# RWKV-7 chunk kernel: the 32×32 triangular inverses go to their matmul layouts by on-chip VectorE block transposes instead of DRAM round trips

A Trainium2 kernel in Tile, reviewed for correctness before it was run.

## The reference

~~~python
import jax, jax.numpy as jnp
from jax import lax
import numpy as np
D_MODEL = 1024
BATCH = 1
SEQ = 2048
DEPTH = 1
MIX_WIDTH = D_MODEL
HG_WIDTH = MIX_WIDTH // 2
HG_HEAD_DIM = 128
HG_HEADS = HG_WIDTH // HG_HEAD_DIM
HG_CHUNK = 64
RW_WIDTH = MIX_WIDTH - HG_WIDTH
RW_HEAD_DIM = 64
RW_HEADS = RW_WIDTH // RW_HEAD_DIM
RW_DECAY_LORA = 64
RW_AAA_LORA = 64
RW_GATE_LORA = 128
RW_COLS = 3 * RW_WIDTH + RW_DECAY_LORA + RW_AAA_LORA + RW_GATE_LORA
HG_COLS = 4 * HG_WIDTH
IN_COLS = HG_COLS + RW_COLS
D_FF = 2816
CONV_WIDTH = 3
NORM_EPS = 1e-6
RW_GN_EPS = 64e-5
L2_EPS = 1e-12
kernel_name = "hybrid_hgrn2_rwkv7_convffn"
def _rmsnorm(x, w):
    xf = x.astype(jnp.float32)
    y = xf * lax.rsqrt(jnp.mean(xf * xf, axis=-1, keepdims=True) + NORM_EPS)
    return (y * w.astype(jnp.float32)).astype(x.dtype)
def _token_shift(z):
    return jnp.pad(z, ((0, 0), (1, 0), (0, 0)))[:, :-1]
def _hgrn2_chunk_scan(q, k, v, logf):
    B, T, H, K = q.shape
    V = v.shape[-1]
    C = HG_CHUNK
    N = T // C
    def to_chunks(z):
        return z.reshape(B, N, C, H, z.shape[-1]).transpose(1, 0, 3, 2, 4)
    qc, kc, vc, gc = to_chunks(q), to_chunks(k), to_chunks(v), to_chunks(logf)
    causal = jnp.tril(jnp.ones((C, C), dtype=bool))[:, :, None]
    def step(S, inp):
        qb, kb, vb, gb = inp
        b = jnp.cumsum(gb, axis=2)
        diff = b[:, :, :, None, :] - b[:, :, None, :, :]
        dec = jnp.exp(jnp.where(causal, diff, -jnp.inf))
        A = jnp.einsum('bhtk,bhsk,bhtsk->bhts', qb, kb, dec)
        o = jnp.einsum('bhts,bhsv->bhtv', A, vb) + jnp.einsum('bhtk,bhkv->bhtv', qb * jnp.exp(b), S)
        b_last = b[:, :, -1:, :]
        S = jnp.exp(b_last[:, :, 0, :])[..., None] * S + jnp.einsum(
            'bhsk,bhsv->bhkv', kb * jnp.exp(b_last - b), vb)
        return S, o
    S0 = jnp.zeros((B, H, K, V), jnp.float32)
    _, o = lax.scan(step, S0, (qc, kc, vc, gc))
    return o.transpose(1, 0, 3, 2, 4).reshape(B, T, H, V)
def _hgrn2_mixer(q_raw, f_raw, i_raw, g_raw, lb, norm_w):
    B, T, _ = q_raw.shape
    f32 = jnp.float32
    def heads(z):
        return z.reshape(B, T, HG_HEADS, HG_HEAD_DIM)
    f = lb + (1.0 - lb) * jax.nn.sigmoid(f_raw.astype(f32))
    q = heads(jax.nn.silu(q_raw.astype(f32))) * (HG_HEAD_DIM ** -0.5)
    k = heads(1.0 - f)
    logf = heads(jnp.log(f))
    v = heads(i_raw.astype(f32))
    o = _hgrn2_chunk_scan(q, k, v, logf)
    o = o * lax.rsqrt(jnp.mean(o * o, axis=-1, keepdims=True) + NORM_EPS)
    o = o.reshape(B, T, HG_WIDTH) * norm_w.astype(f32) * jax.nn.silu(g_raw.astype(f32))
    return o.astype(q_raw.dtype)
def _rwkv7_scan(r, w, k, v, a, b):
    B, T, H, N = r.shape
    def step(S, inp):
        rt, wt, kt, vt, at, bt = inp
        sa = jnp.einsum('bhvk,bhk->bhv', S, at)
        S = S * wt[:, :, None, :] + sa[..., None] * bt[:, :, None, :] + vt[..., None] * kt[:, :, None, :]
        y = jnp.einsum('bhvk,bhk->bhv', S, rt)
        return S, y
    xs = tuple(z.transpose(1, 0, 2, 3) for z in (r, w, k, v, a, b))
    S0 = jnp.zeros((B, H, N, N), jnp.float32)
    _, y = lax.scan(step, S0, xs)
    return y.transpose(1, 0, 2, 3)
def _rwkv7_mixer(r, k, v, wd, ad, gd, w0, w2, a0, a2, g2, k_k, k_a, r_k, ln_w, ln_b):
    B, T, _ = r.shape
    out_dtype = r.dtype
    f32 = jnp.float32
    def heads(z):
        return z.reshape(B, T, RW_HEADS, RW_HEAD_DIM)
    r, k, v = r.astype(f32), k.astype(f32), v.astype(f32)
    w = -jax.nn.softplus(-(w0.astype(f32) + jnp.tanh(wd.astype(f32)) @ w2.astype(f32))) - 0.5
    decay = jnp.exp(-jnp.exp(w))
    a = jax.nn.sigmoid(a0.astype(f32) + ad.astype(f32) @ a2.astype(f32))
    g = jax.nn.sigmoid(gd.astype(f32)) @ g2.astype(f32)
    kk = heads(k * k_k.astype(f32))
    kk = kk / jnp.maximum(jnp.sqrt(jnp.sum(kk * kk, axis=-1, keepdims=True)), L2_EPS)
    k = k * (1.0 + (a - 1.0) * k_a.astype(f32))
    y = _rwkv7_scan(heads(r), heads(decay), heads(k), heads(v), -kk, kk * heads(a))
    mu = jnp.mean(y, axis=-1, keepdims=True)
    var = jnp.mean(jnp.square(y - mu), axis=-1, keepdims=True)
    y = ((y - mu) * lax.rsqrt(var + RW_GN_EPS)).reshape(B, T, RW_WIDTH)
    y = y * ln_w.astype(f32) + ln_b.astype(f32)
    bonus = jnp.sum(heads(r * k * r_k.astype(f32)), axis=-1, keepdims=True) * heads(v)
    y = y + bonus.reshape(B, T, RW_WIDTH)
    return (y * g).astype(out_dtype)
def _conv_ffn(h, w_up, conv_w, conv_b, w_down):
    u = h @ w_up
    C = u.shape[-1]
    u = lax.conv_general_dilated(
        u, conv_w[:, None, :], window_strides=(1,), padding=[(CONV_WIDTH - 1, 0)],
        dimension_numbers=('NWC', 'WIO', 'NWC'), feature_group_count=C) + conv_b
    gate, val = jnp.split(u, 2, axis=-1)
    return (jax.nn.silu(gate) * val) @ w_down
def setup_inputs(seed: int = 0) -> dict:
    key = jax.random.key(seed)
    ks = jax.random.split(key, 24)
    f32 = jnp.float32
    nrm = lambda k, s: jax.random.normal(k, s, f32)
    L = DEPTH
    return {
        "x": nrm(ks[0], (BATCH, SEQ, D_MODEL)),
        "norm1_w": 1.0 + 0.02 * nrm(ks[1], (L, D_MODEL)),
        "w_in": nrm(ks[2], (L, D_MODEL, IN_COLS)) * D_MODEL ** -0.5,
        "hg_lb_logits": 0.1 * nrm(ks[3], (L + 1, HG_WIDTH)),
        "hg_norm_w": 1.0 + 0.02 * nrm(ks[4], (L, HG_WIDTH)),
        "rw_shift_mu": jax.random.uniform(ks[5], (L, RW_COLS), f32),
        "rw_w0": jax.random.uniform(ks[6], (L, RW_WIDTH), f32, -6.5, -1.5),
        "rw_w2": 0.1 * nrm(ks[7], (L, RW_DECAY_LORA, RW_WIDTH)) * RW_DECAY_LORA ** -0.5,
        "rw_a0": 0.1 * nrm(ks[8], (L, RW_WIDTH)),
        "rw_a2": 0.1 * nrm(ks[9], (L, RW_AAA_LORA, RW_WIDTH)) * RW_AAA_LORA ** -0.5,
        "rw_g2": nrm(ks[10], (L, RW_GATE_LORA, RW_WIDTH)) * RW_GATE_LORA ** -0.5,
        "rw_k_k": 0.85 + 0.02 * nrm(ks[11], (L, RW_WIDTH)),
        "rw_k_a": 1.0 + 0.02 * nrm(ks[12], (L, RW_WIDTH)),
        "rw_r_k": 0.1 * nrm(ks[13], (L, RW_WIDTH)),
        "rw_ln_w": 1.0 + 0.02 * nrm(ks[14], (L, RW_WIDTH)),
        "rw_ln_b": 0.02 * nrm(ks[15], (L, RW_WIDTH)),
        "w_out": nrm(ks[16], (L, MIX_WIDTH, D_MODEL)) * MIX_WIDTH ** -0.5,
        "norm2_w": 1.0 + 0.02 * nrm(ks[17], (L, D_MODEL)),
        "w_up": nrm(ks[18], (L, D_MODEL, 2 * D_FF)) * D_MODEL ** -0.5,
        "conv_w": nrm(ks[19], (L, CONV_WIDTH, 2 * D_FF)) * CONV_WIDTH ** -0.5,
        "conv_b": 0.02 * nrm(ks[20], (L, 2 * D_FF)),
        "w_down": nrm(ks[21], (L, D_FF, D_MODEL)) * D_FF ** -0.5,
        "final_norm_w": 1.0 + 0.02 * nrm(ks[22], (D_MODEL,)),
    }
def reference(x, norm1_w, w_in, hg_lb_logits, hg_norm_w, rw_shift_mu, rw_w0, rw_w2, rw_a0, rw_a2,
              rw_g2, rw_k_k, rw_k_a, rw_r_k, rw_ln_w, rw_ln_b, w_out, norm2_w, w_up, conv_w,
              conv_b, w_down, final_norm_w):
    lower_bounds = jnp.cumsum(jax.nn.softmax(hg_lb_logits.astype(jnp.float32), axis=0), axis=0)
    rw_split = np.cumsum([RW_WIDTH, RW_WIDTH, RW_WIDTH, RW_DECAY_LORA, RW_AAA_LORA]).tolist()
    for l in range(DEPTH):
        h = _rmsnorm(x, norm1_w[l])
        proj = h @ w_in[l]
        hg_p, rw_p = proj[..., :HG_COLS], proj[..., HG_COLS:]
        q_raw, f_raw, i_raw, g_raw = jnp.split(hg_p, 4, axis=-1)
        o_hg = _hgrn2_mixer(q_raw, f_raw, i_raw, g_raw, lower_bounds[l], hg_norm_w[l])
        rw_p = rw_p + (_token_shift(rw_p) - rw_p) * rw_shift_mu[l]
        r, k, v, wd, ad, gd = jnp.split(rw_p, rw_split, axis=-1)
        o_rw = _rwkv7_mixer(r, k, v, wd, ad, gd, rw_w0[l], rw_w2[l], rw_a0[l], rw_a2[l], rw_g2[l],
                            rw_k_k[l], rw_k_a[l], rw_r_k[l], rw_ln_w[l], rw_ln_b[l])
        x = x + jnp.concatenate([o_hg, o_rw], axis=-1) @ w_out[l]
        x = x + _conv_ffn(_rmsnorm(x, norm2_w[l]), w_up[l], conv_w[l], conv_b[l], w_down[l])
    return _rmsnorm(x, final_norm_w)
_drawn_inputs = setup_inputs
def setup_inputs(seed=0):
    import zlib
    import numpy as np
    out = dict(_drawn_inputs(seed))
    spreads = {}
    factors = {'norm1_w': 2.872,
     'hg_lb_logits': 8.0,
     'hg_norm_w': 28.146,
     'rw_w2': 36.64,
     'rw_a0': 3.903,
     'rw_a2': 3.794,
     'rw_k_k': 200.0,
     'rw_k_a': 7.288,
     'rw_ln_w': 200.0,
     'rw_ln_b': 200.0,
     'norm2_w': 13.934,
     'conv_b': 13.709,
     'final_norm_w': 22.571}
    for name, (base, spread) in spreads.items():
        noise = np.random.default_rng([zlib.crc32(name.encode()), seed]).standard_normal(out[name].shape)
        drawn = base * np.exp(spread * noise) if base else spread * noise
        out[name] = __import__('jax').numpy.asarray(drawn.astype(out[name].dtype))
    for name, factor in factors.items():
        out[name] = (out[name] * factor).astype(out[name].dtype)
    return out
~~~

## The kernel before

This version passed the check below.

Parts that the change does not touch are left out, as marked.

~~~python
from contextlib import ExitStack
import concourse.bass as bass
import concourse.tile as tile
from concourse import mybir
from concourse._compat import with_exitstack
F32 = mybir.dt.float32
F32R = mybir.dt.float32r
BF16 = mybir.dt.bfloat16
U32 = mybir.dt.uint32
AF = mybir.ActivationFunctionType
ALU = mybir.AluOpType
AX = mybir.AxisListType
PSUM = bass.MemoryType.PSUM
DRAM = bass.MemoryType.DRAM
NOSYNC = mybir.DependencyInfo(mybir.DependencyClass.NoSync, mybir.DependencyReason.DATA)
P = 128
T = 2048
D = 1024
KD = D // P
BLK = 512
NBLK = T // BLK
FF = 2816
NFF = FF // P
TICK = 2000.0
NEG_C = -0.6065306597126334
HG_SCALE = 128.0 ** -0.5
C_CEN, C_ONE, C_S1, C_DG = 0, 128, 256, 384
C_LV = 448
C_SCAN = C_LV + 6 * 64
C_ID = C_SCAN + 512
C_W = C_ID + 128
def make_consts():
    import numpy as np
    c = np.zeros((P, C_W), np.float32)
    p = np.arange(P)[:, None]
    q = np.arange(P)[None, :]
    same = ((p // 64) == (q // 64)).astype(np.float32)
    c[:, C_ID:C_ID + P] = p == q
    c[:, C_CEN:C_CEN + P] = (p == q) - same / 64.0
    c[:, C_ONE:C_ONE + P] = same
    t = np.arange(64)[None, :]
    s = p % 64
    c[:, C_S1:C_S1 + 64] = t > s
    c[:, C_S1 + 64:C_S1 + 128] = t >= s
    c[:, C_DG:C_DG + 64] = t == s
    for l in range(6):
        m = 1 << l
        tq = np.arange(64).reshape(-1, 2, m)[:, 1, :].reshape(1, 32)
        c[:, C_LV + 64 * l:C_LV + 64 * l + 32] = ((tq // (2 * m)) == (s // (2 * m))) & ((s // m) % 2 == 0)
    c[:, C_SCAN:C_SCAN + 512] = (np.arange(512) % 64 != 0)[None, :]
    return c
@with_exitstack
def tile_layer(ctx, tc, consts, x, norm1_w, w_in, hg_lb_logits, hg_norm_w, rw_shift_mu, rw_w0, rw_w2,
# ... lines 54 to 57 left out
    V, S, TE = nc.vector, nc.scalar, nc.tensor
    dma, store = nc.sync.dma_start, nc.gpsimd.dma_start
    cp = ctx.enter_context(tc.tile_pool(name="cp", bufs=1, reuse_waits="tile"))
    dp = ctx.enter_context(tc.tile_pool(name="dp", bufs=1, space=DRAM))
    pools = {}
    cx = ctx.enter_context(ExitStack())
    xp_ = cx.enter_context(tc.tile_pool(name="xp", bufs=1, reuse_waits="tile"))
    def row_tile():
        return xp_.tile([P, 4, D], F32, tag="xt", name="xt", bufs=1)
    ident = cp.tile([P, P], F32, name="ident")
    cst = cp.tile([P, C_ID], F32, name="cst")
    dma(ident, consts[:, C_ID:C_ID + P])
    first = row_tile()
    for i in range(4):
        dma(first[:, i, :], x[0, i * P:(i + 1) * P, :])
    cen = cst[:, C_CEN:C_CEN + P]
    blk1 = cst[:, C_ONE:C_ONE + P]
    s1m = cst[:, C_S1:C_S1 + P]
    dgm = cst[:, C_DG:C_DG + 64]
    scanm = cst[:, C_SCAN:C_SCAN + 512]
    ones = cp.tile([P, P], F32, name="ones")
    V.memset(ones, 1.0)
    def pst(name):
        return pools["ps"].tile([P, 512], F32, tag="mm", name=name, bufs=8)
    def eps_tile(v, name):
        t_ = cp.tile([P, 1], F32, name=name)
# ... lines 84 to 90 left out
    def act(out_, in_, func, **kw):
        want = tables.get(func)
        if want is not None and want != tab["now"]:
            pre = S.preload_act_table_set(want)
            for u_ in tab["uses"]:
                tc.add_manual_dep(pre.ins, u_.ins.name, NOSYNC, reason="table order")
            tab.update(now=want, pre=pre, uses=[])
        i_ = S.activation(out_, in_, func, **kw)
        if want is not None:
            tc.add_manual_dep(i_.ins, tab["pre"].ins.name, NOSYNC, reason="table order")
            tab["uses"].append(i_)
        return i_
    def rstd(pool, xt, name, sqt="nsq", sqb=1):
        sq = pool.tile([P, D], BF16, tag=sqt, name="nsq", bufs=sqb)
        st = pool.tile([P, 2], F32, tag="nst", name=name, bufs=8)
# ... lines 106 to 109 left out
    vt = cp.tile([P, P], F32, name="vt")
    off = {}
    with tc.tile_pool(name="vp", bufs=1, reuse_waits="tile") as vp, tc.tile_pool(name="ps0", bufs=1, space=PSUM, reuse_waits="tile") as pools["ps"]:
        rows = vp.tile([P, P], F32, name="rows")
# ... lines 114 to 131 left out
    lb = cp.tile([P, 12], F32, name="lb")
    lb0 = vt[:, off["lb"]:off["lb"] + 4]
    lb1 = vt[:, off["lb"] + 4:off["lb"] + 8]
    ltmp = cp.tile([P, 16], F32, name="ltmp")
# ... lines 136 to 143 left out
    omu = cp.tile([P, 14], F32, name="omu")
    V.tensor_scalar(omu, vt[:, off["mu"]:off["mu"] + 14], -1.0, 1.0, ALU.mult, ALU.add)
    oka = cp.tile([P, 16], F32, name="oka")[:, 0:4]
    V.tensor_scalar(oka, vt[:, off["ka"]:off["ka"] + 4], -1.0, 1.0, ALU.mult, ALU.add)
    oT = [dp.tile([D, BLK], F32, name=f"oT{b}") for b in range(NBLK)]
    x1d = [dp.tile([BLK, D], F32, name=f"x1d{b}") for b in range(NBLK)]
    h2d = [dp.tile([D, BLK], F32, name=f"h2d{b}") for b in range(NBLK)]
    gd_ = [dp.tile([FF, BLK], F32, name=f"gd{b}") for b in range(NBLK)]
    KH = NFF // 2
    DS = 5
    EARLY = 7
    Sg = [[dp.tile([KH * P, BLK], F32, name=f"Sg{g}{i}") for i in range(4)] for g in range(2)]
    Tw = [dp.tile([KH * P, BLK], F32, name=f"Tw{i}") for i in range(4)]
    def krows(t_, q, kk):
        return t_[(q * KH + kk) * P:(q * KH + kk + 1) * P, :]
    def wd_quarter(q, dh, kk):
        return krows(w_down[0], q, kk)[:, dh * BLK:(dh + 1) * BLK]
    def g_sums(tile_, g, kk):
        a11, a12, a21, a22 = (tile_(krows(gd_[2 * g + u], q, kk)) for u in range(2) for q in range(2))
        V.tensor_add(a22, a21, a22)
        V.tensor_sub(a21, a11, a21)
# ... lines 165 to 168 left out
    DP = (("a", (0, 0), (0, 0)), ("b", (0, 1), (1, 0)), ("a", 1, 1), ("b", 0, 0), ("a", 2, 2), ("a", (1, 1), 3),
          ("b", 3, (1, 1)))
    steps = [(g, p, kk) for g in range(2) for p in range(7) for kk in range(KH) if (g, p) != (0, 1)]
    M2 = [dp.tile([P, BLK], F32, name=f"M2{i}") for i in range(4)]
    def d_loads(s_, tile_):
        g, p, kk = steps[s_]
        _, a, b = DP[p]
        return (tile_(krows(Sg[g][a], 0, kk) if isinstance(a, int) else krows(gd_[2 * g + a[0]], a[1], kk)),
                tile_(krows(Tw[b], 0, kk) if isinstance(b, int) else wd_quarter(*b, kk)))
    def d_matmuls(accs, s_, lhs, rhs, i):
        g, p, kk = steps[s_]
        is_ = slice(i * P, (i + 1) * P)
        mm3(accs[i], (lhs[0][:, is_], lhs[1][:, is_]), rhs, kk == 0 and p in (0, 1, 3), kk == KH - 1, True)
    Ts = [[dp.tile([BLK, BLK], F32, name=f"Ts{h}{i}") for i in range(4)] for h in range(2)]
# ... lines 183 to 197 left out
    def split(pool, src, shape, name, bufs):
        hi = pool.tile(shape, F32R, tag=name + "h", name=name + "h", bufs=bufs)
        lo = pool.tile(shape, F32R, tag=name + "l", name=name + "l", bufs=bufs)
# ... lines 201 to 216 left out
    def phase1(c1):
        hp = c1.enter_context(tc.tile_pool(name="hp", bufs=1, reuse_waits="tile"))
        wp = c1.enter_context(tc.tile_pool(name="wp", bufs=2, reuse_waits="tile"))
        sp = c1.enter_context(tc.tile_pool(name="sp", bufs=1, reuse_waits="tile"))
        rp = c1.enter_context(tc.tile_pool(name="rp", bufs=1, reuse_waits="tile"))
        ps = c1.enter_context(tc.tile_pool(name="ps1", bufs=1, space=PSUM, reuse_waits="tile"))
        w2a2 = hp.tile([P, 512], F32, name="w2a2")
        g2 = hp.tile([P, 512], F32, name="g2")
        lastc = hp.tile([P, 64], F32, name="lastc")
        nc.gpsimd.memset(lastc, 0.0)
        Xc = hp.tile([P, 4, 64], F32, name="Xc")
        nc.gpsimd.memset(Xc, 0.0)
        Sc = hp.tile([P, 4, P], F32, name="Sc")
        nc.gpsimd.memset(Sc, 0.0)
        TTs = hp.tile([P, 16, 64], F32, name="TTs")
        Af = hp.tile([P, 4, P], F32, name="Af")
        for t_ in (TTs, Af):
            nc.gpsimd.memset(t_, 0.0)
        hh = hp.tile([P, KD, BLK], F32R, name="hh")
        hl = hp.tile([P, KD, BLK], F32R, name="hl")
        def bank(kind):
            return ps.tile([P, 512], F32, tag=kind, name=kind, bufs=2)
# ... lines 239 to 242 left out
        def stg(tag, name, bufs):
            return sp.tile([P, BLK], F32, tag=tag, name=name, bufs=bufs)
        def shift_mix(acc, i, y):
            mu = vec("mu", i)
            act(y, acc, AF.Copy, scale=omu[:, i:i + 1])
            V.scalar_tensor_tensor(y[:, 1:], acc[:, :BLK - 1], mu, y[:, 1:], ALU.mult, ALU.add)
            V.scalar_tensor_tensor(y[:, 0:1], lastc[:, i:i + 1], mu, y[:, 0:1], ALU.mult, ALU.add)
# ... lines 250 to 264 left out
        def ev_rkv(nb, p, u):
            def f(acc):
                s_ = p // 2
                if p % 2 == 0:
                    stage[("rkv", nb, s_, u)] = sp.tile([P, 2, BLK], F32, tag=f"s{u}", name=f"rkv{u}")
# ... lines 270 to 286 left out
        def ev_v(nb, j):
            def f(acc):
                t_ = stg("hv", "hv", 2)
                act(t_, acc, AF.Copy)
                stage[("v", nb, j)] = t_
            return f
# ... lines 293 to 304 left out
        def out_block(nb, oh=None, ol=None, then=None):
            for i2 in range(2):
                for dh in range(2):
                    accs = [bank("pj") for _ in range(2)]
                    for k in range(KD):
# ... lines 310 to 317 left out
                        raw = wp.tile([P, 512], F32, tag="wraw", name="woraw", bufs=4)
                        wload(raw, w_out[0, k * P:(k + 1) * P, dh * 512:dh * 512 + 512])
                        wh, wl = split(wp, raw, [P, 512], "w", 4)
                        if k == KD - 2:
                            inputs = dh == 0 and (i2 == 0) == (oh is None)
                            xh = [wp.tile([P, BLK], F32, tag="wraw", name="xh", bufs=4) if inputs else
# ... lines 324 to 354 left out
        def turn(nb):
            t_ = rows[nb]
            for k in range(KD):
                tp = bank("pj")
                for i in range(4):
                    TE.transpose(tp[:, i * P:(i + 1) * P], t_[:, i, k * P:(k + 1) * P], ident)
                act(t_[:, :, k * P:(k + 1) * P], tp.rearrange("p (i t) -> p i t", i=4), AF.Copy)
                yield 436
        def split_h(nb, k):
            src, w = rows[nb][:, :, k * P:(k + 1) * P], vec("n1", k)
            h4, l4 = (t_[:, k, :].rearrange("p (i t) -> p i t", i=4) for t_ in (hh, hl))
            act(h4, src, AF.Copy, scale=w)
            V.scalar_tensor_tensor(l4, src, w, h4.bitcast(F32), ALU.mult, ALU.subtract)
        def next_block(nb, k):
# ... lines 369 to 382 left out
        def o_take(m):
            def f():
                if m == 0:
                    t_ = xp_.tile([P, 2, 2, 4, 256], F32R, tag="xt", name="ohl", bufs=1)
                    rows["O"] = [[t_[:, c, i] for i in range(2)] for c in range(2)]
                t_ = wp.tile([P, 2, 256], F32, tag="wraw", name="oraw", bufs=4)
# ... lines 389 to 392 left out
        def to_h(k, tp, w):
            act(hh[:, k, :], tp, AF.Copy, scale=w)
            V.scalar_tensor_tensor(hl[:, k, :], tp, w, hh[:, k, :].bitcast(F32), ALU.mult, ALU.subtract)
        def to_h2(nb):
            def evict(k, tp, w):
                t_ = wp.tile([P, BLK], F32, tag="wraw", name="h2", bufs=4)
                act(t_, tp, AF.Copy, scale=w)
                dma(h2d[nb][k * P:(k + 1) * P, :], t_)
            return evict
        def constants():
            dma(w2a2[0:64, :], rw_w2[0])
            dma(w2a2[64:128, :], rw_a2[0])
            dma(cst, consts[:, 0:C_ID])
            dma(g2, rw_g2[0])
        def spread():
            while True:
                yield bank("hg")
                yield bank("hg")
                for _ in range(2):
                    t_ = ps.tile([P, 2, BLK], F32, tag="rw", name="rw", bufs=2)
                    yield t_[:, 0]
                    yield t_[:, 1]
        def dense():
# ... lines 416 to 452 left out
            NCOL = len(cols) // NBLK
            Win = [[[dp.tile([P, 4, P], F32, name=f"Win{ct}{k2}{c}") for c in "hl"] for k2 in range(2)]
                   for ct in range(NCOL)]
            loaded = {}
            def load(i):
                if i < len(cols) and i not in loaded:
                    ws, ct = [], cols[i] // P
                    for k2 in range(2):
                        if i < NCOL:
                            raw = wp.tile([P, 4, P], F32, tag="wraw", name="wraw", bufs=4)
# ... lines 463 to 466 left out
                        else:
                            ws.append(tuple(wp.tile([P, 4, P], F32R, tag="w" + c, name="w" + c, bufs=4) for c in "hl"))
# ... lines 469 to 520 left out
        def last_dma(nb):
            return nc.gpsimd.dma_start if nb == NBLK - 1 else dma
        er0 = lambda e: 64 if e == 0 else 0
        def quads():
            return [(b, h, e, u) for b in range(4) for h in range(2) for e in range(2) for u in U]
        def col0(u, e):
            return er0(e) if u == 0 else 64 - er0(e)
        c16 = lambda t_: t_.rearrange("p u (c t) -> p (u c) t", t=64)
        v16 = lambda t_: t_.rearrange("p u (b e t) -> p (u b) e t", e=2, t=64)
        U = range(2)
        def rw_super(nb, s_):
# ... lines 532 to 535 left out
            def tile_(tag, shape, name):
                return rp.tile([P] + shape, F32, tag=tag, name=name)
            def bank2():
                return ps.tile([P, 2, BLK], F32, tag="rw", name="rw", bufs=2)
            ai = tile_("KBT", [2, 2, BLK], "ai")
            a, iW = ai[:, 0], ai[:, 1]
            bs_ = [bank2() for _ in U]
# ... lines 543 to 548 left out
            yield
            mk_ = tile_("M", [4, 2, BLK], "mk")
            c, km, sq = mk_[:, 0], mk_[:, 1], mk_[:, 2]
            for u in U:
# ... lines 553 to 556 left out
            W = tile_("UV", [16, 65], "W")
            WC = tile_("WC", [16, 1], "WC")
# ... lines 559 to 570 left out
            AR = tile_("AR", [2, 2, 8, 64], "AR")
            AT, RT = AR[:, :, 0], AR[:, :, 1]
# ... lines 573 to 576 left out
            BV = tile_("BV", [2, BLK], "BV")
# ... lines 578 to 586 left out
            KB = tile_("KB", [8, 4, 64], "KB")
# ... lines 588 to 593 left out
            M = tile_("M", [2, 2, 4, 2, P], "M")
            for j in range(2):
                for u in U:
# ... lines 597 to 603 left out
                    for h in range(2):
                        V.tensor_mul(M[:, :, u, 2 * j:2 * j + 2, h, :].rearrange("p e b t -> p b e t"),
                                     s1[:, h].rearrange("p (b e t) -> p b e t", e=2, t=P),
                                     s1m.unsqueeze(1).unsqueeze(1).broadcast_to([P, 2, 2, P]))
                    yield
            E = rp.tile([P, 32, 32], F32, tag="E", name="E")
            Ed = dp.tile([64, 32, 32], F32, tag="Ed", name="Ed", bufs=2)
            T0d = dp.tile([2, 64, 32, 16], F32, tag="T0d", name="T0d", bufs=2)
            T1d = dp.tile([64, 16, 2, 32], F32, tag="T1d", name="T1d", bufs=2)
            for e in range(2):
                for q in range(2):
                    r0 = er0(e) + 32 * q
                    m0 = (e * 2 + q) * 16
                    dma(Ed[m0:m0 + 16].rearrange("m s t -> s m t"),
                        M[r0:r0 + 32, e, :, :, :, 32 * q:32 * q + 32].rearrange("p u b h t -> p (u b h) t"))
            for f in range(2):
                dma(E[64 * f:64 * f + 64], Ed)
            KBT = tile_("KBT", [2, 8, P], "KBT")
            for u in U:
                tp = bank2()
                for i in range(8):
                    TE.transpose(tp[:, i // 4, (i % 4) * P:(i % 4 + 1) * P],
                                 KB[:, 4 * u + i // 2, (i % 2) * 2:(i % 2) * 2 + 2, :], ident)
                act(KBT[:, u], tp.rearrange("p j (c t) -> p (j c) t", t=P), AF.Copy)
            yield
            RHS = tile_("KB", [8, 2, P], "RHS")
            UV = tile_("UV", [8, 2, P], "UV")
# ... lines 631 to 639 left out
            tqv = tq.rearrange("p u (b t) -> p (u b) t", t=P)
            act(UV[0:64, :, 0, :], tqv[0:64], AF.Copy)
            act(UV[64:128, :, 1, :], tqv[64:128], AF.Copy)
            act(RHS[64:128, :, :, 0:64], tpv[0:64], AF.Copy)
            act(RHS[0:64, :, :, 0:64], tpv[64:128], AF.Copy)
            done["rw1"] += 1
            yield
            lv = bank2()
            for b, h, e, u in quads():
                kr, c0, sl = 64 - er0(e), col0(u, e), (b * 2 + h) * 64
                TE.matmul(lv[c0:c0 + 64, u, sl:sl + 64], M[kr:kr + 64, e, u, b, h, 0:64],
                          UV[kr:kr + 64, 4 * u + b, e, h * 64:h * 64 + 64], start=True, stop=True,
                          tile_position=(kr, c0))
            lvv = lv.rearrange("p u (b h t) -> p u b h t", h=2, t=64)
            act(RHS[:, 0:4, :, 64:128], lvv[:, 0], AF.Copy)
            for e in range(2):
                r0, c0 = er0(e), col0(1, e)
                act(RHS[r0:r0 + 64, 4:8, :, 64:128], lvv[c0:c0 + 64, 1], AF.Copy)
            yield
            Ti = rp.tile([P, 32, 16], F32, tag="Ti", name="Ti")
            V.memset(Ti, 0.0)
            for f in range(2):
                V.memset(Ti[64 * f:64 * f + 64].rearrange("m a b -> m (a b)")[:, 16 * f:16 * f + 496:33], 1.0)
            yield
            for j in range(31):
                nr, ncol = 31 - j, j // 2 + 1
                tmp = rp.tile([P, 144], F32, tag="etmp", name="etmp")
                tv = tmp[:, 0:nr * ncol].rearrange("m (a b) -> m a b", b=ncol)
                V.tensor_mul(tv, E[:, j, j + 1:32].unsqueeze(2).broadcast_to([P, nr, ncol]),
                             Ti[:, j, 0:ncol].unsqueeze(1).broadcast_to([P, nr, ncol]))
                V.tensor_add(Ti[:, j + 1:32, 0:ncol], Ti[:, j + 1:32, 0:ncol], tv)
                if j % 4 == 3:
                    yield
            TiT = rp.tile([P, 16, 32], F32, tag="E", name="TiT")
            dma(T0d.rearrange("f m t c -> (f m) t c"), Ti)
            act(TiT, Ti.rearrange("m a b -> m b a"), AF.Copy)
            for f in range(2):
                dma(T1d[:, :, f, :], TiT[64 * f:64 * f + 64])
            TZ = tile_("XH", [2, 2, 4, 2, 32], "TZ")
            for e in range(2):
                r0 = er0(e)
                for f in range(2):
                    dma(TZ[r0:r0 + 32, 0].rearrange("p u b h t -> p (u b h) t")[:, :, 16 * f:16 * f + 16],
                        T0d[f, 32 * e:32 * e + 16].rearrange("m t c -> t m c"))
                for q in range(2):
                    m0 = (e * 2 + q) * 16
                    dma(TTs[r0 + 32 * q:r0 + 32 * q + 32, :, 32 * q:32 * q + 32],
                        T1d[m0:m0 + 16].rearrange("m c f t -> (c f) m t"))
            for _ in range(2):
                yield
            z = bank2()
            for b, h, e, u in quads():
                r0 = er0(e)
                c0, sl = r0 + 32 - 32 * u, u * 256 + (b * 2 + h) * 32
                TE.matmul(z[c0:c0 + 32, 0, sl:sl + 32], M[r0:r0 + 32, e, u, b, h, 32:64],
                          TZ[r0:r0 + 32, 0, u, b, h, :], start=True, stop=True, tile_position=(r0, c0))
            for u in U:
                for e in range(2):
                    r1 = er0(e) + 32
                    c0 = r1 - 32 * u
                    act(TZ[r1:r1 + 32, 1, u].rearrange("p b h (c f) -> p (b h) f c", f=2),
                        z[c0:c0 + 32, 0, u * 256:u * 256 + 256].rearrange("p (s f c) -> p s f c", f=2, c=16), AF.Copy)
            yield
            z2 = bank2()
            for b, h, e, u in quads():
                r0 = er0(e)
                c0, sl = r0 + 32 * u, u * 256 + (b * 2 + h) * 32
                TE.matmul(z2[c0:c0 + 32, 0, sl:sl + 32], TZ[r0 + 32:r0 + 64, 1, u, b, h, :],
                          TTs[r0 + 32:r0 + 64, u * 8 + b * 2 + h, 32:64], start=True, stop=True,
                          tile_position=(r0 + 32, c0))
            for u in U:
                for e in range(2):
                    r0 = er0(e)
                    c0 = r0 + 32 * u
                    act(TTs[r0:r0 + 32, 8 * u:8 * u + 8, 32:64],
                        z2[c0:c0 + 32, 0, u * 256:u * 256 + 256].rearrange("p (s t) -> p s t", t=32), AF.Copy)
            yield
            qus = [bank2() for _ in U]
            for b, h, e, u in quads():
                r0, c0, sl = er0(e), col0(u, e), ((b % 2) * 2 + h) * P
                TE.matmul(qus[u][c0:c0 + 64, b // 2, sl:sl + P], TTs[r0:r0 + 64, u * 8 + b * 2 + h, :],
                          RHS[r0:r0 + 64, 4 * u + b, h, :], start=True, stop=True, tile_position=(r0, c0))
            quv = [qus[u].rearrange("p j (b h t) -> p (j b) h t", h=2, t=P) for u in U]
            act(M[:, 0, 0, :, :, 0:64], quv[0][:, :, :, 0:64], AF.Copy)
            for e in range(2):
                r0, c0 = er0(e), col0(1, e)
                act(M[r0:r0 + 64, 0, 1, :, :, 0:64], quv[1][c0:c0 + 64, :, :, 0:64], AF.Copy)
            for u in U:
                for e in range(2):
                    r0, c0 = er0(e), col0(u, e)
                    act(UV[r0:r0 + 64, 4 * u:4 * u + 4, e, :].rearrange("p b (h t) -> p b h t", t=64),
                        quv[u][c0:c0 + 64, :, :, 64:128], AF.Copy)
            yield
            for u in U:
                Q, G = M[:, 0, u, :, :, 0:64], M[:, 1, u, :, :, 0:64]
                yg = bank2()
                for w in range(2):
                    for b in range(4):
                        for e in range(2):
                            rs_ = slice(er0(e), er0(e) + 64)
                            sl = w * 256 + b * 64
                            for h in range(2):
                                rhs = (M[rs_, e, u, b, h, 64:128] if w == 0
                                       else KBT[rs_, u, 2 * b + e, h * 64:h * 64 + 64])
                                TE.matmul(yg[h * 64:h * 64 + 64, e, sl:sl + 64], Q[rs_, b, h, :], rhs,
                                          start=True, stop=True, tile_position=(er0(e), h * 64))
                ygv = yg.rearrange("p e (w b t) -> p w e b t", w=2, t=64)
                V.tensor_add(G.rearrange("p b e t -> p e b t"), ygv[:, 1],
                             dgm.unsqueeze(1).unsqueeze(1).broadcast_to([P, 2, 4, 64]))
                RTe = RT[:, u].rearrange("p (b e) t -> p e b t", e=2)
                V.tensor_add(RTe, ygv[:, 0], RTe)
            yield
            XH = tile_("XH", [2, 9, 64], "XH")
            V.tensor_copy(XH[:, :, 0, :], Xc[:, 2 * s_:2 * s_ + 2, :])
            xp, yp = bank2(), bank2()
            for u in U:
                for ch in range(8):
                    b, e = ch // 2, ch % 2
                    for h in range(2):
                        TE.matmul(xp[h * 64:h * 64 + 64, u, ch * 64:ch * 64 + 64], KBT[:, u, ch, h * 64:h * 64 + 64],
                                  UV[:, 4 * u + b, e, h * 64:h * 64 + 64], start=ch == 0, stop=False,
                                  tile_position=(0, h * 64), skip_group_check=True)
            for u in U:
                for ch in range(8):
                    b, e = ch // 2, ch % 2
                    for h in range(2):
                        TE.matmul(yp[h * 64:h * 64 + 64, u, ch * 64:ch * 64 + 64],
                                  UV[:, 4 * u + b, e, h * 64:h * 64 + 64], M[:, e, u, b, h, 64:128], start=ch == 0,
                                  stop=False, tile_position=(0, h * 64), skip_group_check=True)
            yield
            WC2 = WC.rearrange("p (u c) t -> p u c t", u=2)
            for ch in range(8):
                b, e = ch // 2, ch % 2
                cs_ = slice(ch * 64, ch * 64 + 64)
                for u in U:
                    for h in range(2):
                        hr = slice(h * 64, h * 64 + 64)
                        TE.matmul(xp[hr, u, cs_], M[hr, 1, u, b, e, 0:64], XH[hr, u, ch, :], start=False,
                                  stop=ch == 7, tile_position=(h * 64, h * 64), skip_group_check=True)
                V.tensor_mul(XH[:, :, ch + 1, :], xp[:, :, cs_], WC2[:, :, ch].broadcast_to([P, 2, 64]))
                yield
            V.tensor_copy(Xc[:, 2 * s_:2 * s_ + 2, :], XH[:, :, 8, :])
            for u in U:
                for ch in range(8):
                    cs_ = slice(ch * 64, ch * 64 + 64)
                    for h in range(2):
                        hr = slice(h * 64, h * 64 + 64)
                        TE.matmul(yp[hr, u, cs_], XH[hr, u, ch, :], RT[hr, u, ch, :], start=False, stop=ch == 7,
                                  tile_position=(h * 64, h * 64), skip_group_check=True)
            yo = tile_("KB", [2, 2, BLK], "yo")
            y1, y2 = yo[:, 0], yo[:, 1]
            act(y1, yp, AF.Square)
# ... lines 792 to 812 left out
        def hg_unit(nb, j):
            q, f, v, gg = (stage.pop((n_, nb, j)) for n_ in "qfvg")
            k = rp.tile([P, BLK], F32, tag="hk", name="hk")
            V.tensor_scalar(k, f, -1.0, 1.0, ALU.mult, ALU.add)
            VT = rp.tile([P, 4, P], F32, tag="VT", name="VT")
            tp = bank("hg")
            for b in range(4):
                TE.transpose(tp[:, b * P:(b + 1) * P], v[:, b * P:(b + 1) * P], ident)
            act(VT, tp.rearrange("p (b t) -> p b t", t=P), AF.Copy)
            yield
            A = rp.tile([P, 4, 64], F32, tag="hA", name="A")
            Pf = f
            Sf = rp.tile([P, BLK], F32, tag="Sf", name="Sf")
            V.memset(Sf.rearrange("p (n e) -> p n e", e=2)[:, :, 1:2], 1.0)
            def scaled(l):
                m = 1 << l
                X = rp.tile([P, BLK], F32, tag="hX", name="hX", bufs=3)
# ... lines 830 to 832 left out
                if l == 0:
                    act(vw(X)[:, :, 0, :], vw(k)[:, :, 0, :], AF.Copy)
                    act(vw(Sf)[:, :, 0, :], vw(Pf)[:, :, 1, :], AF.Copy)
                else:
                    V.tensor_mul(vw(X)[:, :, 0, :], vw(k)[:, :, 0, :], vw(Sf)[:, :, 0, :])
                    V.tensor_mul(vw(Sf)[:, :, 0, :], vw(Sf)[:, :, 0, :],
                                 vw(Pf)[:, :, 1, m - 1:m].broadcast_to([P, n_, m]))
                V.tensor_mul(vw(Pf)[:, :, 1, :], vw(Pf)[:, :, 1, :],
                             vw(Pf)[:, :, 0, m - 1:m].broadcast_to([P, n_, m]))
                return X
            def level(lp, off, kt, qt, l=None):
                w = 64 if l is None else 32
                for b in range(4):
                    for e in range(2):
# ... lines 847 to 849 left out
                        if l is not None:
                            m = 1 << l
                            qs = qs.rearrange("p (n e m) -> p n e m", e=2, m=m)[:, :, 1, :]
                            o = o.rearrange("p (n m) -> p n m", m=m)
                        TE.matmul(o, kt[:, t0:t0 + 64], qs, start=True, stop=True, tile_position=(0, e * 64))
            def take(l, lp, off):
                m = 1 << l
                mk = cst[:, C_LV + 64 * l:C_LV + 64 * l + 32].bitcast(U32).rearrange("p (n m) -> p n m", m=m)
                V.copy_predicated(A.rearrange("p b (n e m) -> p b n e m", e=2, m=m)[:, :, :, 1, :],
                                  mk.unsqueeze(1).broadcast_to([P, 4, 32 // m, m]),
                                  lp[:, off:off + 128].rearrange("p (b n m) -> p b n m", b=4, m=m))
            Xs = []
# ... lines 862 to 866 left out
            for l in range(3):
                level(l1, l * 128, Xs[l], Xs[l], l)
            V.tensor_mul(A, l0[:, 0:256].rearrange("p (b t) -> p b t", t=64), dgm.unsqueeze(1).broadcast_to([P, 4, 64]))
            for l in range(3):
                take(l, l1, l * 128)
# ... lines 872 to 879 left out
            for l in range(3, 6):
                take(l, l1, (l - 3) * 128)
            act(Af[0:64, :, 0:64], A[0:64], AF.Copy)
            act(Af[64:128, :, 64:128], A[64:128], AF.Copy)
            yield
            X = scaled(6)
# ... lines 886 to 888 left out
            KT = rp.tile([P, 4, P], F32, tag="Sf", name="KT")
# ... lines 890 to 893 left out
            for b in range(4):
                TE.matmul(lp[0:64, b * 64:b * 64 + 64], X[:, b * P:b * P + 64], X[:, b * P + 64:b * P + 128],
                          start=True, stop=True, tile_position=(0, 0))
            act(KT, tp.rearrange("p (b t) -> p b t", t=P), AF.Copy)
            act(Af[0:64, :, 64:128], lp[0:64, 0:256].rearrange("p (b t) -> p b t", t=64), AF.Copy)
            yield
            SH = rp.tile([P, 5, P], F32, tag="SH", name="SH")
# ... lines 901 to 914 left out
            sq = rp.tile([P, BLK], F32, tag="hk", name="osq")
# ... lines 916 to 971 left out
    pools["ps"] = ctx.enter_context(tc.tile_pool(name="ps2", bufs=1, space=PSUM, reuse_waits="tile"))
    cvp = ctx.enter_context(tc.tile_pool(name="cvp", bufs=1, reuse_waits="tile"))
    cvt = cvp.tile([P, 3 * 44 + 44], F32, name="cvt")
    dstate = {}
    with ExitStack() as c2:
        wr = c2.enter_context(tc.tile_pool(name="wr2", bufs=1, reuse_waits="tile"))
        hp = c2.enter_context(tc.tile_pool(name="hp2", bufs=1, reuse_waits="tile"))
        hr = c2.enter_context(tc.tile_pool(name="hr2", bufs=1, reuse_waits="tile"))
        uw = c2.enter_context(tc.tile_pool(name="uw2", bufs=1, reuse_waits="tile"))
        B_ = {}
        for nm in ("h0", "h1", "h4", "l4", "h2", "l2", "h6", "l0", "l1", "h3", "l3", "l6", "h5", "l5"):
            B_[nm] = hp.tile([P, 4, BLK], F32 if nm[1] == "2" else F32R, tag="B" + nm, name="B" + nm)
        Bh, Bl = ([B_[f"{c}{i}"] for i in range(7)] for c in "hl")
        loader = [dma]
        def raw_(src):
            t_ = hr.tile([P, BLK], F32, tag="br", name="br", bufs=6)
# ... lines 988 to 995 left out
        def up_raw(fb):
            A = []
            for u in range(2):
                for q in range(2):
                    raw = wr.tile([P, 4, P], F32, tag="uraw", name="uraw", bufs=6)
                    c0 = u * FF + fb * P
                    loader[0](raw, w_up[0, q * 512:q * 512 + 512, c0:c0 + P].rearrange("(k p) c -> p k c", p=P))
                    A.append(raw)
            return A
        with tc.tile_pool(name="op", bufs=1, reuse_waits="tile") as op_:
            crow = [op_.tile([88, P], F32, name=f"crow{i}") for i in range(2)]
# ... lines 1007 to 1015 left out
            def load(t_, src):
                i_ = dma(t_, src)
                if order[0] is not None:
                    tc.add_manual_dep(i_.ins, order[0].ins.name, NOSYNC, reason="order of loads")
# ... lines 1020 to 1022 left out
            def ring(nm, src):
                t_, n_ = rings[nm]
                if len(n_) < 3:
                    v = wr.tile([P, 4, P], F32, tag="uraw", name="uraw", bufs=6).rearrange("p k c -> p (k c)")
# ... lines 1027 to 1035 left out
            def weights(k, dh):
                raw = ring("w", w_out[0, k * P:(k + 1) * P, dh * 512:dh * 512 + 512])
                wh, wl = (op_.tile([P, 512], F32R, tag="wo" + c, name="wo" + c, bufs=3) for c in "hl")
# ... lines 1039 to 1041 left out
            def x_tile(i):
                xt[i] = op_.tile([P, 512], F32, tag="xh", name="xh", bufs=8)
# ... lines 1044 to 1075 left out
        with tc.tile_pool(name="up", bufs=1, reuse_waits="tile") as up:
            Bh[2], Bl[2] = (hp.tile([P, 4, BLK], F32R, tag=f"B{c}2", name=f"B{c}2") for c in "hl")
            halo = up.tile([P, 2 * NFF + 52, 2], F32, name="halo")
# ... lines 1079 to 1082 left out
            def norm_last(b, i2):
                xt = []
                def load():
                    for q in range(2):
                        xt.append(up.tile([P, D], F32, tag="xt2", name="xt2", bufs=2))
# ... lines 1088 to 1090 left out
                def evict(k, tp, w):
                    t_ = hr.tile([P, 256], F32, tag="br", name="h2", bufs=6)
                    act(t_, tp, AF.Copy, scale=w)
                    dma(h2d[b][k * P:(k + 1) * P, i2 * 256:i2 * 256 + 256], t_)
                g = transposed(xt, "n2", lambda: pst("tp"), evict)
# ... lines 1096 to 1108 left out
            QB = [(q, b) for q in range(2) for b in range(2)]
# ... lines 1110 to 1142 left out
            def between():
# ... lines 1144 to 1152 left out
                for i in range(4):
                    t_ = raw_(None)
                    act(t_, accs[i], AF.Copy)
                    dma(M2[i], t_)
                yield
            def weight_sums(a11, a21, a22):
                s1, s2 = (uw.tile([P, 4, P], F32, tag=nm, name=nm, bufs=1) for nm in ("s1", "s2"))
# ... lines 1160 to 1162 left out
            def run():
# ... lines 1164 to 1169 left out
                for n in range(2 * NFF + 1):
                    h, fb = n // NFF, n % NFF
                    if n < 2 * NFF:
# ... lines 1173 to 1191 left out
                        def part(acc, tag):
                            m = up.tile([P, BLK], F32, tag=tag, name=tag, bufs=1)
# ... lines 1194 to 1212 left out
                    cg = up.tile([P, 16 + 2 * BLK], F32, tag="cg", name="cg", bufs=2)[:, 0:2 + 2 * BLK]
                    cv = up.tile([P, 16 + 2 * BLK], F32, tag="cv", name="cv", bufs=2)[:, 0:2 + 2 * BLK]
# ... lines 1215 to 1233 left out
                    def late(h=h, fb=fb, operand=operand, prod=prod, acc_a=acc_a, acc_d=acc_d, a22=a22, a12=a12, cg=cg,
# ... lines 1235 to 1244 left out
                        for u, c in ((0, cg), (1, cv)):
# ... lines 1246 to 1248 left out
                            y = up.tile([P, 2 * BLK], F32, tag=f"y{u}", name=f"y{u}", bufs=1)
# ... lines 1250 to 1261 left out
    with tc.tile_pool(name="dn", bufs=1, reuse_waits="tile") as dn:
        ops, xts, pend, m2 = {}, {}, [], {}
        N = len(steps)
        def d_raw(tag):
            def f(src):
                t_ = dn.tile([P, BLK], F32, tag=tag, name=tag, bufs=6)
# ... lines 1268 to 1271 left out
        XT = (5, 6, 8, 9)
        def load(s_):
            if s_ < N and s_ not in raws:
                g, p, kk = steps[s_]
                raws[s_] = d_loads(s_, d_raw("draw"))
                if p == 0 and kk in XT or p == 2 - g and kk in (1, 3, 5, 7):
                    u, i = (0, XT.index(kk)) if p == 0 else (1, kk // 2)
                    t_ = dn.tile([P, D], F32, tag="xt3", name="xt3", bufs=12)
# ... lines 1280 to 1310 left out
        fw = dn.tile([P, D], F32, name="fw")
        dma(fw, final_norm_w.unsqueeze(0).broadcast_to([P, D]))
        sums_at = {KH + 6 * j + 2: EARLY + j for j in range(KH - EARLY)}
        for s_ in range(DS, N):
# ... lines 1315 to 1333 left out
            if (g, p) == (0, 2):
                if kk == 0:
                    for i in range(4):
                        m2[i] = dn.tile([P, BLK], F32, tag="m2", name="m2", bufs=4)
# ... lines 1338 to 1344 left out
_INS = ["x", "norm1_w", "w_in", "hg_lb_logits", "hg_norm_w", "rw_shift_mu", "rw_w0", "rw_w2", "rw_a0", "rw_a2",
        "rw_g2", "rw_k_k", "rw_k_a", "rw_r_k", "rw_ln_w", "rw_ln_b", "w_out", "norm2_w", "w_up", "conv_w",
        "conv_b", "w_down", "final_norm_w"]
_OUTS = [((1, T, D), "float32")]
def kernel(**inputs):
# ... lines 1350 to 1356 left out
    args.append(nc.dram_tensor("in_consts_dram", (P, C_W), F32, kind="ExternalInput").ap())
    for name in _INS:
        a = _np.ascontiguousarray(inputs[name])
        arrays[f"in_{name}_dram"] = a
        args.append(nc.dram_tensor(f"in_{name}_dram", a.shape, _mybir.dt.from_np(a.dtype), kind="ExternalInput").ap())
    for i, (shape, dtype) in enumerate(_OUTS):
        dt = _mybir.dt.from_np(_np.dtype(dtype))
        args.append(nc.dram_tensor(f"out_{i}_dram", shape, dt, kind="ExternalOutput").ap())
# ... lines 1365 to 1370 left out
~~~

## The change

The change takes the DRAM round trip out of the path after the forward substitution, where the inverse blocks were written to `T0d` and `T1d` and read back in two layouts. The column-parity halves now sit on adjacent partitions (`E[f:P:2]`), so each group of 16 matrices fills one 32-partition block. One VectorE transpose then gives row-major inverses in `TZ`, and four more write the transposed blocks into `TTs`. The two unit diagonals are seeded from two new parity columns in the constants.

~~~diff
--- before.py
+++ after.py
@@ -26,17 +26,20 @@
 HG_SCALE = 128.0 ** -0.5
 C_CEN, C_ONE, C_S1, C_DG = 0, 128, 256, 384
 C_LV = 448
 C_SCAN = C_LV + 6 * 64
-C_ID = C_SCAN + 512
+C_PAR = C_SCAN + 512
+C_ID = C_PAR + 2
 C_W = C_ID + 128
 def make_consts():
     import numpy as np
     c = np.zeros((P, C_W), np.float32)
     p = np.arange(P)[:, None]
     q = np.arange(P)[None, :]
     same = ((p // 64) == (q // 64)).astype(np.float32)
     c[:, C_ID:C_ID + P] = p == q
+    for f in range(2):
+        c[:, C_PAR + f] = np.arange(P) % 2 == f
     c[:, C_CEN:C_CEN + P] = (p == q) - same / 64.0
     c[:, C_ONE:C_ONE + P] = same
     t = np.arange(64)[None, :]
     s = p % 64
@@ -607,18 +610,16 @@
                                      s1m.unsqueeze(1).unsqueeze(1).broadcast_to([P, 2, 2, P]))
                     yield
             E = rp.tile([P, 32, 32], F32, tag="E", name="E")
             Ed = dp.tile([64, 32, 32], F32, tag="Ed", name="Ed", bufs=2)
-            T0d = dp.tile([2, 64, 32, 16], F32, tag="T0d", name="T0d", bufs=2)
-            T1d = dp.tile([64, 16, 2, 32], F32, tag="T1d", name="T1d", bufs=2)
             for e in range(2):
                 for q in range(2):
                     r0 = er0(e) + 32 * q
                     m0 = (e * 2 + q) * 16
                     dma(Ed[m0:m0 + 16].rearrange("m s t -> s m t"),
                         M[r0:r0 + 32, e, :, :, :, 32 * q:32 * q + 32].rearrange("p u b h t -> p (u b h) t"))
             for f in range(2):
-                dma(E[64 * f:64 * f + 64], Ed)
+                dma(E[f:P:2], Ed)
             KBT = tile_("KBT", [2, 8, P], "KBT")
             for u in U:
                 tp = bank2()
                 for i in range(8):
@@ -658,9 +659,10 @@
             yield
             Ti = rp.tile([P, 32, 16], F32, tag="Ti", name="Ti")
             V.memset(Ti, 0.0)
             for f in range(2):
-                V.memset(Ti[64 * f:64 * f + 64].rearrange("m a b -> m (a b)")[:, 16 * f:16 * f + 496:33], 1.0)
+                V.tensor_copy(Ti.rearrange("m a b -> m (a b)")[:, 16 * f:16 * f + 496:33],
+                              cst[:, C_PAR + f:C_PAR + f + 1].broadcast_to([P, 16]))
             yield
             for j in range(31):
                 nr, ncol = 31 - j, j // 2 + 1
                 tmp = rp.tile([P, 144], F32, tag="etmp", name="etmp")
@@ -669,43 +671,36 @@
                              Ti[:, j, 0:ncol].unsqueeze(1).broadcast_to([P, nr, ncol]))
                 V.tensor_add(Ti[:, j + 1:32, 0:ncol], Ti[:, j + 1:32, 0:ncol], tv)
                 if j % 4 == 3:
                     yield
-            TiT = rp.tile([P, 16, 32], F32, tag="E", name="TiT")
-            dma(T0d.rearrange("f m t c -> (f m) t c"), Ti)
-            act(TiT, Ti.rearrange("m a b -> m b a"), AF.Copy)
-            for f in range(2):
-                dma(T1d[:, :, f, :], TiT[64 * f:64 * f + 64])
-            TZ = tile_("XH", [2, 2, 4, 2, 32], "TZ")
-            for e in range(2):
-                r0 = er0(e)
-                for f in range(2):
-                    dma(TZ[r0:r0 + 32, 0].rearrange("p u b h t -> p (u b h) t")[:, :, 16 * f:16 * f + 16],
-                        T0d[f, 32 * e:32 * e + 16].rearrange("m t c -> t m c"))
-                for q in range(2):
-                    m0 = (e * 2 + q) * 16
-                    dma(TTs[r0 + 32 * q:r0 + 32 * q + 32, :, 32 * q:32 * q + 32],
-                        T1d[m0:m0 + 16].rearrange("m c f t -> (c f) m t"))
+            TZ = tile_("XH", [16, 16, 2], "TZ")
+            V.transpose(TZ.rearrange("p c m f -> p (c m f)"), Ti.rearrange("m t c -> m c t"))
+            ZT = tile_("E", [16, 32], "ZT")
+            TZm = TZ.rearrange("p c m f -> p m c f")
+            for q in (1, 0):
+                for e in range(2):
+                    r0 = er0(e) + 32 * q
+                    V.transpose(TTs[r0:r0 + 32, :, 32 * q:32 * q + 32], TZm[r0:r0 + 32])
             for _ in range(2):
                 yield
             z = bank2()
             for b, h, e, u in quads():
                 r0 = er0(e)
                 c0, sl = r0 + 32 - 32 * u, u * 256 + (b * 2 + h) * 32
                 TE.matmul(z[c0:c0 + 32, 0, sl:sl + 32], M[r0:r0 + 32, e, u, b, h, 32:64],
-                          TZ[r0:r0 + 32, 0, u, b, h, :], start=True, stop=True, tile_position=(r0, c0))
+                          TZm[r0:r0 + 32, u * 8 + b * 2 + h], start=True, stop=True, tile_position=(r0, c0))
             for u in U:
                 for e in range(2):
                     r1 = er0(e) + 32
                     c0 = r1 - 32 * u
-                    act(TZ[r1:r1 + 32, 1, u].rearrange("p b h (c f) -> p (b h) f c", f=2),
-                        z[c0:c0 + 32, 0, u * 256:u * 256 + 256].rearrange("p (s f c) -> p s f c", f=2, c=16), AF.Copy)
+                    act(ZT[r1:r1 + 32, 8 * u:8 * u + 8],
+                        z[c0:c0 + 32, 0, u * 256:u * 256 + 256].rearrange("p (s t) -> p s t", t=32), AF.Copy)
             yield
             z2 = bank2()
             for b, h, e, u in quads():
                 r0 = er0(e)
                 c0, sl = r0 + 32 * u, u * 256 + (b * 2 + h) * 32
-                TE.matmul(z2[c0:c0 + 32, 0, sl:sl + 32], TZ[r0 + 32:r0 + 64, 1, u, b, h, :],
+                TE.matmul(z2[c0:c0 + 32, 0, sl:sl + 32], ZT[r0 + 32:r0 + 64, u * 8 + b * 2 + h, :],
                           TTs[r0 + 32:r0 + 64, u * 8 + b * 2 + h, 32:64], start=True, stop=True,
                           tile_position=(r0 + 32, c0))
             for u in U:
                 for e in range(2):
~~~

## The check

The check is the build for the chip, then a run in the instruction-level simulator with its race detector on. The run must end, and the outputs must be finite and agree with the reference within bounds. The ways it can end:

A. it passes
B. a data race: two accesses to the same memory (SBUF, PSUM or DRAM) that nothing orders, a PSUM bank conflict among them
C. a semaphore race: a wait that different increments can meet, or an increment or clear that is not ordered with a wait and can change what the wait sees
D. deadlock or hang: instructions wait on each other for ever, whether the build finds the cycle, the simulator stops, or the run times out
E. NaN or inf turns up in an output or on the way
F. wrong values: finite, but they differ from the reference by more than the check allows
G. a read of memory that was never written or still holds another tile's data, or an access out of bounds
H. the build refuses the kernel: no space, an operand or instruction that the hardware rules do not allow, or a check of the builder such as low-precision accumulation
I. the chip stops the program with an error

## The review, before the run

**Partition layout, old against new (least trust).** `Ed` is still filled with `m0 = (e * 2 + q) * 16` from `M[r0:r0 + 32, e, ...]`, where `r0 = er0(e) + 32 * q`. Here `er0 = lambda e: 64 if e == 0 else 0`, so e=0 lives on partitions 64–127 of `M` and e=1 on 0–63.

The new `dma(E[f:P:2], Ed)` puts matrix m on partitions 2m and 2m+1. With m = (2e+q)·16 + s and s = 8u+2b+h, that is p = 32·(2e+q) + 2s + f. So e=0 occupies partitions 0–63 of `E` and `Ti`, and e=1 occupies 64–127.

The old path did not care. Its DMAs addressed `T0d[f, 32 * e:32 * e + 16]` and `T1d[m0:m0 + 16]` by m, and sent them to partitions `r0`. The new path has no such routing. As the Trainium skill's VectorE page says, this transpose works on independent 32×32 blocks, so data stays in its 32-partition block.

First transpose: the input is viewed as (c, t), and block c sends `Ti[32B+2s+f, t, c]` to `TZ[32B+t, c, s, f]`, with B = 2e+q. Inside a block this is right: `TZm[32B+t, s, (c f)]` is inverse s of block B at row t, column 2c+f.

The readers use `r0 = er0(e) + 32 * q`:
- `V.transpose(TTs[r0:r0 + 32, :, 32 * q:32 * q + 32], TZm[r0:r0 + 32])`: for e=0, q=0, r0=64, so B=2, which holds e=1, q=0. For e=0, q=1, r0=96, so B=3, which holds e=1, q=1. For e=1, r0 is 0 or 32, which holds e=0.
- The z matmul pairs `M[r0:r0 + 32, e, ...]` with `TZm[r0:r0 + 32, ...]`, so the off-diagonal block of one chunk meets the other chunk's inverse.

Example: u=b=h=0, e=0, q=0 is m=0 on partitions 0 and 1. The z matmul for it reads `TZm[64:96, 0]`, which came from partitions 64 and 65, that is m=32 (e=1). Every pair of adjacent chunks (ch = 2b+e) has its triangular inverses exchanged. `m0 = r0 // 2` would line the two up, but that line is unchanged.

The inverses are not near enough to identity for this to hide. Each row has up to 31 off-diagonal products of normalised keys, and `qus`, `UV`, `Q`, `G` and the carried state all use them. The RWKV half is group-normalised, scaled by a weight of about 200 and fed to `w_out`. The matmuls elsewhere are split high/low, so bounds are presumably tight. Values should stay finite.

**Diagonal seed.** Offsets 16f+33i give row 2i+f, column i, 16 elements. The parity column writes 1 on matching partitions and 0 on others, at disjoint positions for the two f. Correct. `cst` has width `C_ID`, so it includes `C_PAR`, and `constants()` loads it.

**z/z2 column order.** `TZm` columns are (c f), the natural order. `ZT` keeps it, so dropping the f/c reorder is right.

**Slots.** `ZT` reuses tag "E" after the substitution's last read of `E`; `TZ` is read before `XH` takes its slot. Sizes 512 against 1024 and 1152 floats fit. Tile orders these.

**Uninitialised reads.** `ZT` is written on partitions r0+32 to r0+63 for both e and read there only. All of `TZ` is written. The never-written quarter of `TTs` keeps its memset zeros.

**Build rules.** The stepped partition slice appears only in a DMA, as the leading dimension; the one-row-step rule on the SBUF page of the Trainium skill concerns compute engines. The first transpose mixes a 2-D output with a 3-D input, the four into `TTs` a 3-D output with a 4-D input, and the z matmul mixes a 32-wide output with a (16, 2) moving operand; element counts match, but a shape check could object. `cst` grows by 8 bytes per partition in a crowded SBUF.

**Races, semaphores.** Tile tracks all these tiles; removing the DRAM hops removes edges rather than adding unordered ones.

Chances: A 5%, B 2%, C 1%, D 1%, E 3%, F 74%, G 2%, H 11%, I 1%.
Forecast: F

## The result

The version gave wrong values.

~~~text
output 0 (1, 2048, 1024): relative error 9.356e-02 (under 2e-2 is asked for); farthest at (0, 447, 128): -35.74055099487305 for -23.574928283691406
~~~

## The repair

A later version passed the same check. Against the failing version:

~~~diff
--- before.py
+++ after.py
@@ -608,19 +608,19 @@
                         V.tensor_mul(M[:, :, u, 2 * j:2 * j + 2, h, :].rearrange("p e b t -> p b e t"),
                                      s1[:, h].rearrange("p (b e t) -> p b e t", e=2, t=P),
                                      s1m.unsqueeze(1).unsqueeze(1).broadcast_to([P, 2, 2, P]))
                     yield
             E = rp.tile([P, 32, 32], F32, tag="E", name="E")
             Ed = dp.tile([64, 32, 32], F32, tag="Ed", name="Ed", bufs=2)
             for e in range(2):
                 for q in range(2):
                     r0 = er0(e) + 32 * q
-                    m0 = (e * 2 + q) * 16
+                    m0 = r0 // 2
                     dma(Ed[m0:m0 + 16].rearrange("m s t -> s m t"),
                         M[r0:r0 + 32, e, :, :, :, 32 * q:32 * q + 32].rearrange("p u b h t -> p (u b h) t"))
             for f in range(2):
                 dma(E[f:P:2], Ed)
             KBT = tile_("KBT", [2, 8, P], "KBT")
             for u in U:
                 tp = bank2()
                 for i in range(8):
                     TE.transpose(tp[:, i // 4, (i % 4) * P:(i % 4 + 1) * P],
~~~

## Why

The fault is a mismatch between an unchanged numbering and a new route that needs a different one.

The line `m0 = (e * 2 + q) * 16` numbers the 64 matrices with e=0 first. The rows they come from, and the rows that later code uses, start at `er0(e) + 32 * q`, and `er0 = lambda e: 64 if e == 0 else 0` puts e=0 on the upper half.

The old code kept `Ed`, `T0d` and `T1d` in matrix order. Its DMAs read `T0d[f, 32 * e:32 * e + 16]` and `T1d[m0:m0 + 16]` by matrix number and wrote each result to partitions chosen from `r0`. The difference between the two orders was undone there.

The new code removes that step. `dma(E[f:P:2], Ed)` puts matrix m on partitions 2m and 2m+1, so each group of 16 matrices starts at partition 2·m0.

- (e=0, q=0): m0 = 0, partitions 0–31; readers use 64–95.
- (e=0, q=1): m0 = 16, partitions 32–63; readers use 96–127.
- (e=1, q=0): m0 = 32, partitions 64–95; readers use 0–31.
- (e=1, q=1): m0 = 48, partitions 96–127; readers use 32–63.

The forward substitution works partition by partition, and the VectorE transposes work on 32×32 blocks. The first transpose writes `TZ` within the same 32-partition block. The later `V.transpose(TTs[r0:r0 + 32, :, 32 * q:32 * q + 32], TZm[r0:r0 + 32])` reads and writes the same block. Nothing moves a group from one half to the other.

Every e=0 reader therefore gets the e=1 inverse with the same b, h and u, and the reverse. Since `b, e = ch // 2, ch % 2`, adjacent 64-token chunks have exchanged their diagonal inverses. The z and z2 matmuls then build the off-diagonal block from the chunk's own `M[r0:r0 + 32, e, u, b, h, 32:64]` between two inverses of its neighbour. `qus` applies the result to the right `RHS`, and `UV`, `Q`, `G` and the carried state `Xc` follow.

All operands are finite and fully written, so the run ends normally. The output is off by a relative error of 9.356e-02 against a limit of 2e-2.

The repair changes only this one line, to `m0 = r0 // 2`. That gives 32, 48, 0 and 16 for the four groups, so 2·m0 equals `r0` in each case and every inverse is computed on the partitions where it is read. `m0` has no other use in the lines printed, because the reads of `T1d` through it went away with the change. This cures the data placement; it does not loosen or hide the check.

The parity columns, the diagonal seed, the four `TTs` transposes, `ZT` and its column order, the `(c f)` view and the stepped slice `E[f:P:2]` are identical in the version that passed. None of them needed to change once the matrices were numbered in partition order.

The evidence does not settle why the error is 9 percent and not some other size, nor why the farthest element is at token 447, channel 128. `w_out` mixes all channels, and no intermediate tensor was compared.

## On a chip

Yes, it would do harm: each chunk would use its neighbour's diagonal inverses, and the result would be wrong with nothing in this code path to report it. This rests on the code's own indices and on the Trainium skill's VectorE page, which says the engine's transpose handles independent 32×32 blocks. No run on a chip is shown.

## The review in hindsight

The review was right in both cause and letter. The deciding step was to compute p = 32·(2e+q) + 2s + f from the new load and set it beside `r0 = er0(e) + 32 * q` with real numbers, taking into account that `er0(0)` is 64. It then noticed that the old DMAs addressed by m and so had hidden the difference. It also named the line that the repair later used, `m0 = r0 // 2`.

Two supporting remarks were weaker than the layout argument. "The inverses are not near enough to identity for this to hide" was argued without numbers, and "bounds are presumably tight" was inferred from the high/low splitting. The result bears out the first. The limit turned out to be 2e-2, which the error exceeds more than four times over; that does not show the limit to be as tight as the splitting suggested.

The doubt that "a shape check could object" to the transposes and the (16, 2) moving operand was left open, within the 11% given to H. The repaired version keeps those lines and passes the build.

## What to carry to other kernels

When a change replaces a DRAM round trip with on-chip moves, list every permutation that the removed DMAs performed, because a DMA addressed by index can silently reconcile two orderings. The VectorE transpose works in 32×32 blocks, so where it reads and writes the same partition block and no other step moves the group, each group must already sit in the partition block where its readers look. Compute the partition of one concrete element at the producer and at the consumer for every value of each half index, especially where a helper such as `er0` reverses the order.
